# A change to a kernel

A Trainium2 kernel in Tile. Each change is traced through the code before it is run; then its result is given, and at the end why.

## The inputs

From the reference program:

~~~python
D_MODEL = 1024
BATCH = 1
SEQ = 1024
DEPTH = 1
CHUNK = 64
W_LRU = D_MODEL
LRU_HEADS = 16
LRU_HEAD_DIM = W_LRU // LRU_HEADS
CONV_WIDTH = 4
LRU_C = 8.0
W_POOL = D_MODEL
POOL_WINDOWS = (2, 4, 8, 16)
POOL_GROUPS = len(POOL_WINDOWS)
POOL_GROUP_DIM = W_POOL // POOL_GROUPS
LN_EPS = 1e-5
DEEPNORM_ALPHA = (2.0 * DEPTH) ** 0.25
DEEPNORM_BETA = (8.0 * DEPTH) ** -0.25
IN_WIDTH = 2 * W_LRU + 2 * W_POOL + 2 * D_MODEL
kernel_name = "hybrid_rglru_multiscale_pool_gated"
_drawn_inputs = setup_inputs
def setup_inputs(seed: int = 0) -> dict:
    key = jax.random.key(seed)
    ks = jax.random.split(key, 20)
    f32 = jnp.float32
    x = jax.random.normal(ks[0], (BATCH, SEQ, D_MODEL), f32)
    w_in = jax.random.normal(ks[1], (DEPTH, D_MODEL, IN_WIDTH), f32) * D_MODEL ** -0.5
    b_in = 0.01 * jax.random.normal(ks[2], (DEPTH, IN_WIDTH), f32)
    conv_w = jax.random.normal(ks[3], (DEPTH, CONV_WIDTH, W_LRU), f32) * CONV_WIDTH ** -0.5
    conv_b = 0.01 * jax.random.normal(ks[4], (DEPTH, W_LRU), f32)
    w_rgate = jax.random.normal(ks[5], (DEPTH, LRU_HEADS, LRU_HEAD_DIM, LRU_HEAD_DIM), f32) * LRU_HEAD_DIM ** -0.5
    b_rgate = 0.01 * jax.random.normal(ks[6], (DEPTH, W_LRU), f32)
    w_igate = jax.random.normal(ks[7], (DEPTH, LRU_HEADS, LRU_HEAD_DIM, LRU_HEAD_DIM), f32) * LRU_HEAD_DIM ** -0.5
    b_igate = 0.01 * jax.random.normal(ks[8], (DEPTH, W_LRU), f32)
    a_c = jax.random.uniform(ks[9], (DEPTH, W_LRU), f32, 0.9, 0.999)
    sig = a_c ** (1.0 / LRU_C)
    lru_lambda = jnp.log(sig) - jnp.log1p(-sig)
    w_pool = jax.random.normal(ks[10], (DEPTH, POOL_GROUPS, POOL_GROUP_DIM, POOL_GROUP_DIM), f32) * POOL_GROUP_DIM ** -0.5
    b_pool = 0.01 * jax.random.normal(ks[11], (DEPTH, W_POOL), f32)
    pool_scale = 1.0 + 0.1 * jax.random.normal(ks[12], (DEPTH, W_POOL), f32)
    w_proj_a = jax.random.normal(ks[13], (DEPTH, W_LRU, D_MODEL), f32) * (W_LRU ** -0.5 * DEEPNORM_BETA)
    w_proj_b = jax.random.normal(ks[14], (DEPTH, W_POOL, D_MODEL), f32) * (W_POOL ** -0.5 * DEEPNORM_BETA)
    w_out = jax.random.normal(ks[15], (DEPTH, D_MODEL, D_MODEL), f32) * (D_MODEL ** -0.5 * DEEPNORM_BETA)
    b_out = 0.01 * jax.random.normal(ks[16], (DEPTH, D_MODEL), f32)
    ln_gain = 1.0 + 0.02 * jax.random.normal(ks[17], (DEPTH, D_MODEL), f32)
    ln_bias = 0.02 * jax.random.normal(ks[18], (DEPTH, D_MODEL), f32)
    return {"x": x, "w_in": w_in, "b_in": b_in, "conv_w": conv_w, "conv_b": conv_b,
            "w_rgate": w_rgate, "b_rgate": b_rgate, "w_igate": w_igate, "b_igate": b_igate,
            "lru_lambda": lru_lambda, "w_pool": w_pool, "b_pool": b_pool, "pool_scale": pool_scale,
            "w_proj_a": w_proj_a, "w_proj_b": w_proj_b, "w_out": w_out, "b_out": b_out,
            "ln_gain": ln_gain, "ln_bias": ln_bias}
def setup_inputs(seed=0):
    import zlib
    import numpy as np
    out = dict(_drawn_inputs(seed))
    spreads = {}
    factors = {'b_in': 8.0,
     'conv_b': 8.0,
     'w_rgate': 2.686,
     'b_rgate': 200.0,
     'b_igate': 200.0,
     'b_pool': 8.0,
     'pool_scale': 6.966,
     'b_out': 6.838,
     'ln_gain': 23.812,
     'ln_bias': 24.028}
    for name, (base, spread) in spreads.items():
        noise = np.random.default_rng([zlib.crc32(name.encode()), seed]).standard_normal(out[name].shape)
        drawn = base * np.exp(spread * noise) if base else spread * noise
        out[name] = __import__('jax').numpy.asarray(drawn.astype(out[name].dtype))
    for name, factor in factors.items():
        out[name] = (out[name] * factor).astype(out[name].dtype)
    return out
~~~

## The kernel

This version passes the check below. Parts that the changes do not touch are left out, as marked.

~~~python
import re
from contextlib import ExitStack, contextmanager
import numpy as np
from numpy.lib.stride_tricks import as_strided
import concourse.bass as bass
import concourse.tile as tile
from concourse import mybir
from concourse._compat import with_exitstack
F32 = mybir.dt.float32
F32R = mybir.dt.float32r
AF = mybir.ActivationFunctionType
ALU = mybir.AluOpType
P = 128
S = 1024
D = 1024
NK = D // P
H = 512
ALPHA = 2.0 ** 0.25
LRU_C = 8.0
EPS = 1e-5
WINDOWS = (2, 4, 8, 16)
PAD = 16
WARM = 8
NW = 10
NR = 4
NWORK = 10
BANDWIDTH = {"SP": 270e3, "POOL": 120e3}
LATEST = 40.0
SWITCH = 4.0
HOLD = 0.3
LEAD = 25.0
POOL3 = 3
SOON = 2.0
SHORT = ("ps", "e")
SHORT_LATEST = 1.0
AHEAD_OF = {"k": 6, "e": 2, "gr": 1, "x": 2}
C_BIN = 0
C_CONVB = 48
C_CONVW = 56
C_BR = 88
C_BI = 96
C_LAM = 104
C_BP = 112
C_PS = 120
NPC = 128
class Ref:
    def __init__(self, tile_, v, chain=()):
        self.tile, self.v, self.chain = tile_, v, chain
    @property
    def shape(self):
        return self.v.shape
    def _view(self, v, name, *a, **k):
        return Ref(self.tile, v, self.chain + ((name, a, k),))
    def __getitem__(self, key):
        return self._view(self.v[key], "__getitem__", key)
    def bitcast(self, dt):
        return self._view(self.v, "bitcast", dt)
    def unsqueeze(self, i):
        return self._view(np.expand_dims(self.v, i), "unsqueeze", i)
    def to_broadcast(self, shape):
        return self._view(np.broadcast_to(self.v, shape), "to_broadcast", shape)
# ... lines 62 to 85 left out
    def offset(self):
        return self.v.__array_interface__["data"][0] - Ref.base.__array_interface__["data"][0]
    def region(self):
        f = self.tile.width
        r0, c0 = divmod(self.offset(), f)
        rn, bits = 0, 1 << c0
        for n, st in sorted(zip(self.v.shape, self.v.strides), key=lambda x: x[1]):
            if st >= f:
                rn += (n - 1) * (st // f)
            elif st and n > 1:
                one, bits = bits, 0
                for k in range(n):
                    bits |= one << k * st
        return r0, r0 + rn, bits
    def place(self):
        t = self.tile.placed()
        for name, a, k in self.chain:
            t = getattr(t, name)(*a, **k)
        return t
class Slot:
    def __init__(self, pool, shape, dt, tag, name):
        self.pool, self.args, self.tag, self.name = pool, (list(shape), dt), tag, name
        self.width = shape[-1] if pool.dram else int(np.prod(shape[1:]))
        self.rows = int(np.prod(shape)) // self.width
        self.real, self.users, self.writes, self.reads = None, [], [], []
        self.held, self.left, self.end = False, 0, 0.0
    def placed(self):
        if self.real is None:
            self.real = self.pool.real.tile(*self.args, tag=self.tag or self.name, name=self.name)
        return self.real
class Pool:
    def __init__(self, real, bufs, dram):
        self.real, self.bufs, self.dram = real, bufs, dram
        self.tags = {}
    def tile(self, shape, dt, tag=None, name=None):
        t = Slot(self, shape, dt, tag, name)
        strides = np.cumprod([1] + list(shape[:0:-1]))[::-1]
        return Ref(t, as_strided(Ref.base, shape, strides))
class Task:
    __slots__ = ("i", "eng", "op", "args", "kw", "outs", "ins", "deps", "users", "time", "wait", "table", "due",
                 "start", "end", "left", "ready", "chain", "dma", "new", "late")
class Plan:
    TABLES = {AF.Sigmoid: {"sig"}, AF.Tanh: {"sig", "exp", "silu"}, AF.Exp: {"exp"}, AF.Sqrt: {"sqrt"}, AF.Silu: {"silu"}}
    def __init__(self, tc):
        self.tc, self.tasks, self.chained, self.last, self.late = tc, [], [set()], {}, LATEST
        for name, eng in (("tensor", "PE"), ("vector", "DVE"), ("scalar", "ACT"), ("gpsimd", "POOL"), ("sync", "SP")):
            setattr(self, name, Engine(self, name, eng))
    @contextmanager
    def in_order(self, *engines):
        self.chained.append(set(engines))
        yield
        self.chained.pop()
    @contextmanager
    def within(self, us):
        self.late, late = us, self.late
        yield
        self.late = late
    def add(self, name, eng, op, args, kw):
        t = Task()
        t.late = self.late
        t.i, t.eng, t.op, t.args, t.kw = len(self.tasks), eng, (name, op), args, kw
        refs = [a for a in list(args) + list(kw.values()) if isinstance(a, Ref)]
        out = args[0]
        t.outs = [out] if isinstance(out, Ref) else []
        t.ins = refs[1:] if t.outs else refs
        t.deps, t.users, t.new = set(), [], []
        add = kw.get("accum_op") is not None or (op == "matmul" and not kw.get("start"))
        for refs, write in ((t.ins, False), (t.outs, True)):
            for r in refs:
                s = r.tile
                if t.i not in s.users[-1:]:
                    s.users.append(t.i)
                a0, a1, b = g = r.region()
                for old in ((s.writes, s.reads) if write else (s.writes,)):
                    for (c0, c1, d), j in old:
                        if j != t.i and c0 <= a1 and a0 <= c1 and d & b:
                            t.deps.add(j)
                if write:
                    for old in (s.writes, s.reads):
                        old[:] = [x for x in old if not (a0 <= x[0][0] and x[0][1] <= a1 and x[0][2] & b == x[0][2])]
                (s.writes if write else s.reads).append((g, t.i))
                if write and s.tag and not s.pool.dram:
                    t.new.append(s)
        t.chain = self.last.get(eng) if eng in ("PE", "POOL") or any(eng in c for c in self.chained) else None
        self.last[eng] = t.i
        self.cost(t, add)
        self.tasks.append(t)
    def cost(self, t, add):
        name, op = t.op
# ... lines 175 to 177 left out
        if op == "dma_start":
            size = 4 * int(np.prod(out.shape))
            t.dma = size / BANDWIDTH[t.eng]
            t.time = 1.05 if t.eng == "POOL" else 0.07
            t.wait = t.time + 1.9 + t.dma
        elif t.eng == "PE":
            rows = t.args[1].shape[0]
            t.time = (n / 2400 + 0.016) * (0.5 if rows < P else 1.0)
            t.wait = t.time + 0.2
        elif t.eng == "ACT":
            func = t.args[2] if op == "activation" else None
            t.table = self.TABLES.get(func)
            t.time = 0.105 + n * 0.00093 if op == "activation" and func is not AF.Identity else 0.12 + n * 0.00083
            t.wait = t.time + 0.14
        elif t.eng == "DVE":
            if op == "tensor_tensor_scan":
                t.time = 0.06 + n * 0.0021
            elif op in ("tensor_scalar", "memset"):
                t.time = 0.07 + n * (0.00076 if out.tile.name.startswith("xc") else 0.00054)
            elif op == "bn_stats":
                t.time = 0.56
            elif op == "scalar_tensor_tensor" and isinstance(t.args[2], Ref) and n == S:
                t.time = 1.30
            else:
                t.time = 0.065 + n * 0.001045
            t.wait = t.time + 0.14
        else:
            t.time = 0.15 + n * 0.002
            t.wait = t.time + 0.1
    def order(self):
        T = self.tasks
        for t in T:
            for j in t.deps:
                T[j].users.append(t.i)
        clock, pos = 1.5, []
        ideal = {}
        for t in T:
            if t.eng == "PE":
                ideal[t.i] = clock
                clock += t.time
            pos.append(clock)
        for t in reversed(T):
            short = t.eng != "PE" and any(r.tile.tag in SHORT for r in t.ins)
            t.due = ideal.get(t.i, pos[t.i] + (SHORT_LATEST if short else t.late))
            for u in t.users:
                t.due = min(t.due, T[u].due - t.wait)
        tags = {}
        for t in T:
            t.left, t.ready, t.start = len(t.deps), 0.0, None
            for s in t.new:
                if s.left == 0:
                    s.left = len(s.users)
                    tags.setdefault(s.tag, ([0.0] * s.pool.bufs, []))[1].append(s)
        free = {e: 0.0 for e in ("PE", "DVE", "ACT", "POOL", "SP")}
        waiting = {e: [] for e in free}
        pe = [t for t in T if t.eng == "PE"]
        state = {"table": None, "SP": 0.0, "POOL": 0.0, "pe": 0}
        def slots(t, now, commit=False):
            when = now
            for s in t.new:
                if not s.held:
                    times, queue = tags[s.tag]
                    ahead = queue.index(s)
                    if ahead >= AHEAD_OF.get(s.tag, 1) or len(times) <= ahead:
                        return None
                    when = max(when, sorted(times)[ahead])
                    if commit:
                        s.held = True
                        queue.remove(s)
                        times.remove(max((x for x in times if x <= now), default=min(times)))
            return when
        def begin(t, now):
            slots(t, now, True)
            if t.table and state["table"] not in t.table:
                now += 1.29
                state["table"] = min(t.table)
            t.start = now
            free[t.eng] = now + t.time
            if t.dma:
                state[t.eng] = max(now + t.time + 1.2, state[t.eng]) + t.dma
                t.end = state[t.eng] + 0.7
            else:
                t.end = now + t.wait
            for u in t.users:
                u = T[u]
                u.left -= 1
                u.ready = max(u.ready, now + t.time if u.eng == t.eng and not t.dma else t.end)
                if u.left == 0 and u.eng != "PE":
                    waiting[u.eng].append(u)
            for r in {x.tile: x for x in t.outs + t.ins}:
                r.left -= 1
                r.end = max(r.end, t.end)
                if r.left == 0 and r.tag and not r.pool.dram:
                    tags[r.tag][0].append(r.end)
        for t in T:
            if t.left == 0 and t.eng != "PE":
                waiting[t.eng].append(t)
        now, done = 0.0, 0
        while done < len(T):
            moved = True
            while moved:
                moved = False
                while state["pe"] < len(pe) and pe[state["pe"]].left == 0:
                    t = pe[state["pe"]]
                    when = slots(t, max(free["PE"], t.ready))
# ... lines 283 to 323 left out
            if done < len(T):
                if not times:
                    raise RuntimeError("stuck at %.1f: %s" % (now, [(t.op, t.args[0].tile.name if isinstance(t.args[0], Ref) else "", t.i) for e in waiting for t in waiting[e]][:20] + [[(k, len(v[0]), [s.name for s in v[1][:3]]) for k, v in tags.items()], T[pe[state["pe"]].i].args[0].tile.name]))
                now = min(times)
        return sorted(T, key=lambda t: (t.start, t.i))
    def emit(self):
        order = self.order()
        nc = self.tc.nc
        with self.tc.manual_schedule():
            for t in order:
                a = [x.place() if isinstance(x, Ref) else x for x in t.args]
                k = {n: x.place() if isinstance(x, Ref) else x for n, x in t.kw.items()}
                getattr(getattr(nc, t.op[0]), t.op[1])(*a, **k)
class Engine:
    def __init__(self, plan, name, eng):
        self.plan, self.name, self.eng = plan, name, eng
    def __getattr__(self, op):
        return lambda *a, **k: self.plan.add(self.name, self.eng, op, a, k)
@with_exitstack
def layer_kernel(ctx: ExitStack, tc: tile.TileContext, xq, x, w_in, par, wg, w_pool, wpa, wpb, w_out, rows, out):
    nc = Plan(tc)
    def pool(name, bufs, space=None):
        kw = {} if space is None else {"space": space}
        return Pool(ctx.enter_context(tc.tile_pool(name=name, bufs=bufs, **kw)), bufs, space is bass.MemoryType.DRAM)
    const = pool("const", 1)
# ... lines 349 to 356 left out
    def xt(name, dt=F32R, shape=(P, 2, H)):
        return xpool.tile(list(shape), dt, tag="x", name=name)
    def wt(name, dt=F32R, shape=(P, 2, H)):
        return wpool.tile(list(shape), dt, tag="w", name=name)
    def rt(name, dt=F32, shape=(P, 2, H)):
        return rpool.tile(list(shape), dt, tag="r", name=name)
    def kt(name, dt=F32, w=S):
        return kpool.tile([P, w], dt, tag="k", name=name)
    def et(name):
        return epool.tile([P, H], F32, tag="e", name=name)
    def bank(name):
        return psum.tile([P, H], F32, tag="ps", name=name)
    HALF = [slice(0, H), slice(H, S)]
    V, A = nc.vector, nc.scalar
    par_sb = const.tile([P, NPC], F32, name="par_sb")
    def pcol(base, c):
        return par_sb[:, base + c:base + c + 1]
    def split(raw, hi, lo):
        A.copy(hi, raw)
        V.tensor_tensor(lo, raw, hi.bitcast(F32), ALU.subtract)
    def passes(ps, w, m, first, last):
        (wh, wl), (mh, ml) = w, m
        for i, (a, b) in enumerate(((wh, mh), (wh, ml), (wl, mh))):
            nc.tensor.matmul(ps, a, b, start=first and i == 0, stop=last and i == 2, skip_group_check=True)
    KQ = 4
    class Weights:
        def __init__(self, name, w1, w2):
            self.name, self.out, self.tiles = name, {}, {}
            self.ra, self.rb = rt(f"ra_{name}"), rt(f"rb_{name}")
            nc.sync.dma_start(self.ra, w1)
            nc.sync.dma_start(self.rb, w2)
        def pair(self, tag, js):
            hi, lo = self.tiles[tag] = wt(f"{tag}h_{self.name}"), wt(f"{tag}l_{self.name}")
            for i, j in enumerate(js):
                self.out[j] = (hi[:, i, :], lo[:, i, :])
            return hi, lo
        def split(self, tag, raw, js):
            split(raw, *self.pair(tag, js))
        def sums75(self, t=None):
            self.sb = self.rb if t is None else t
            V.tensor_tensor(self.sb[:, 1, :], self.rb[:, 0, :], self.rb[:, 1, :], ALU.add)
            V.tensor_tensor(self.sb[:, 0, :], self.ra[:, 0, :], self.rb[:, 0, :], ALU.add)
        def sums63(self, t=None):
            self.sa = self.ra if t is None else t
            V.tensor_tensor(self.sa[:, 0, :], self.sb[:, 1, :], self.ra[:, 0, :], ALU.add)
            V.tensor_tensor(self.sa[:, 1, :], self.sa[:, 0, :], self.ra[:, 1, :], ALU.add)
        def split4(self):
            hl = wt(f"wd_{self.name}")
            split(self.rb[:, 1, :], hl[:, 0, :], hl[:, 1, :])
            self.out[4] = (hl[:, 0, :], hl[:, 1, :])
        def step(self, js):
            if js == "12":
                self.split("wa", self.ra, (1, 2))
            elif js == "75":
                self.sums75()
                self.split("wb", self.sb, (7, 5))
            elif js == "63":
                self.sums63()
                self.split("wc", self.sa, (6, 3))
            elif js == "63 apart":
                self.sums63(rt(f"sa_{self.name}"))
                self.split("wc", self.sa, (6, 3))
            else:
                self.split4()
    def product(ps, w, X, j, first, last):
        for q in range(KQ):
            sl = slice(q * P, (q + 1) * P)
            passes(ps, (w[j][0][:, sl], w[j][1][:, sl]), X[j][q], first and q == 0, last and q == KQ - 1)
    class Group:
        def __init__(self, name, w, X, *takes):
            self.name, self.w, self.X, self.takes = name, w, X, takes
        def mul(self, ps, j, first, last):
            product(ps, self.w, self.X, j, first, last)
        def copied(self, n, ps):
            t = et(f"{n}_{self.name}")
            A.copy(t, ps)
            return t
        def take(self, i, *args):
            self.takes[i](*args)
        def m1(self):
            self.a = bank(f"a_{self.name}")
            self.mul(self.a, 1, True, False)
            self.t1 = self.copied("m1", self.a)
        def m2(self):
            e = bank(f"e_{self.name}")
            self.mul(e, 2, True, True)
            self.take(0, e, self.t1)
        def m6(self):
            self.mul(self.a, 6, False, False)
            self.u2 = self.copied("u2", self.a)
        def m7(self):
            self.c = bank(f"c_{self.name}")
            self.mul(self.c, 7, True, False)
            self.t7 = self.copied("m7", self.c)
        def m5(self):
            self.mul(self.a, 5, False, False)
            self.take(3, self.a, self.t7)
        def m4(self):
            self.mul(self.c, 4, False, True)
            self.take(2, self.c, self.u2)
        def m3(self):
            self.mul(self.a, 3, False, True)
            self.take(1, self.a)
        def sums(self, between):
            self.m7()
            between()
            self.a = bank(f"a_{self.name}")
            self.mul(self.a, 6, True, False)
            self.u2 = self.copied("u2", self.a)
            self.m4()
            self.m5()
        def rest1(self):
            b = bank(f"b_{self.name}")
            self.mul(b, 1, True, True)
            self.t1 = self.copied("m1", b)
            self.takes[4](self.t1)
        def rest3(self):
            self.mul(self.a, 3, False, True)
            self.take(1, self.a, self.t1)
    XA, ZA, XB, ZB, GA, GB = (8 * i for i in range(6))
    order = [("G", 0)]
    for c in range(6):
        order += [("A", c), ("G", c + 1)]
    order += [("A", 6), ("G", 7), ("A", 7)] + [("B", c) for c in range(NK)]
    def blocks_of(kind, c):
        if kind == "A":
            return XA + c, ZA + c
        if kind == "B":
            return XB + c, ZB + c
        sec = GA if c < 4 else GB
        return sec + c % 4, sec + c % 4 + 4
    def weights_steps(i):
        kind, c = order[i]
        n1, n2 = blocks_of(kind, c)
        return Weights(f"{kind}{c}", w_in[n1], w_in[n2])
    def load_group(i):
        w = weights_steps(i)
        for js in ("4", "75", "63 apart", "12") if i >= len(order) - 2 else ("12", "4", "75", "63"):
            w.step(js)
        return w.out
    gw = {}
    def load_g(c):
        raw = gpool.tile([P, P], F32, tag="gr", name=f"gr{c}")
        hi = gpool.tile([P, P], F32R, tag="gh", name=f"gh{c}")
        lo = gpool.tile([P, P], F32R, tag="gl", name=f"gl{c}")
        nc.sync.dma_start(raw, wg[c])
        split(raw, hi, lo)
        gw[c] = hi, lo
    HEAD = [slice(0, 64), slice(64, 128)]
    LO, HI = HEAD
    sc_a = const.tile([P, 8], F32, name="sc_a")
    sc_t = const.tile([P, 8], F32, name="sc_t")
    nps = const.tile([P, 8], F32, name="nps")
    def both(t, m1):
        for sl in HALF:
            V.tensor_tensor(t[:, sl], t[:, sl], m1, ALU.add)
    y_d = {n: dram.tile([NK, P, S], F32, tag=f"y{n}", name=f"y{n}") for n in "ab"}
    def negative(c):
        return HALF[1 if c < KQ else 0]
    def store_y(n, c, y):
        nc.sync.dma_start(y_d[n][c], y)
    jobs = []
    pace = const.tile([P, 32], F32, name="pace")
    paced = const.tile([P, 32], F32, name="paced")
    def run_jobs(n, i=None, t=None):
        if jobs and i is not None:
            A.copy(pace[:, i:i + 1], t[:, 0:1])
            nc.gpsimd.tensor_copy(paced[:, i:i + 1], pace[:, i:i + 1])
        for _ in range(min(n, len(jobs))):
            jobs.pop(0)()
    def add_to(t, u):
        nc.gpsimd.dma_start(t, u, accum_op=ALU.add, max_dma_last_dim=2048)
    def summed(name, *terms):
        t = dram.tile([KQ, P, H], F32, tag=name, name=name)
        jobs.append(lambda: nc.gpsimd.dma_start(t, terms[0]))
        for u in terms[1:]:
            jobs.append(lambda: add_to(t, u))
        return t
    def weight_sums(n, w):
        a11, a12, a21, a22 = (w[KQ * i:KQ * i + KQ, :, KQ * k:KQ * k + KQ, :].rearrange("n p k m -> n p (k m)")
                              for i in range(2) for k in range(2))
        p1 = summed(f"p1{n}", a21, a22)
        p3 = summed(f"p3{n}", a11, a21)
        p2 = summed(f"p2{n}", a11, p1)
        src["w", n] = {1: a11, 2: a12, 4: a22, 5: p1, 6: p2, 7: p3, 3: summed(f"p4{n}", a12, p2)}
    def input_sums1(n):
        b11, b12 = (y_d[n][0:KQ, :, sl] for sl in HALF)
        t1 = summed(f"t1{n}", b11, b12)
        src["x", n] = {1: b11, 5: t1, 7: summed(f"t3{n}", b12), 6: summed(f"t2{n}", t1), 4: summed(f"t4{n}", t1)}
    def input_sums2(n):
        b21, b22 = (y_d[n][KQ:, :, sl] for sl in HALF)
        for j, u in ((6, b22), (7, b22), (4, b22), (4, b21)):
            jobs.append(lambda j=j, u=u: add_to(src["x", n][j], u))
        src["x", n].update({2: b21, 3: b22})
    src = {}
    def a_outputs(c):
        xp, zt = kt(f"xp{c}", w=S + 3), kt(f"z{c}")
        V.memset(xp[:, 0:3], 0.0)
        def c11(ps, m1):
            V.scalar_tensor_tensor(xp[:, 3:3 + H], ps, pcol(C_BIN + XA, c), m1, ALU.add, ALU.add)
        def c12(ps, rest=None):
            if rest is None:
                A.activation(xp[:, 3 + H:], ps, AF.Identity, bias=pcol(C_BIN + XA, c))
            else:
                V.scalar_tensor_tensor(xp[:, 3 + H:], ps, pcol(C_BIN + XA, c), rest, ALU.add, ALU.add)
        def c21(ps, u2):
            V.tensor_tensor(zt[:, HALF[0]], ps, u2, ALU.add)
        def c22(ps, m7):
            V.tensor_tensor(zt[:, HALF[1]], ps, m7, ALU.add)
        def c2(m1):
            both(zt, m1)
        return (xp, zt), (c11, c12, c21, c22, c2)
    def a_front(c, xp, zt):
        xc = kt(f"xc{c}")
        V.tensor_scalar(xc, xp[:, 0:S], pcol(C_CONVW, 4 * c), pcol(C_CONVB, c), ALU.mult, ALU.add)
        for j in range(1, 4):
            V.scalar_tensor_tensor(xc, xp[:, j:j + S], pcol(C_CONVW, 4 * c + j), xc, ALU.mult, ALU.add)
        xh, xl = kt(f"xch{c}", F32R), kt(f"xcl{c}", F32R)
        split(xc, xh, xl)
        A.activation(zt, zt, AF.Silu, bias=pcol(C_BIN + ZA, c), scale=-1.0)
        return xc, xh, xl
    def a_gates(c, xc, xh, xl, sz):
        gh, gl = gw[c]
        if c + 1 < NK:
            load_g(c + 1)
        r, i = kt(f"r{c}"), kt(f"i{c}")
        for h in range(2):
            pg = [bank(f"ps_g{c}_{h}_{n}") for n in range(2)]
            for k, (w, m) in enumerate(((gh, xh), (gh, xl), (gl, xh))):
                for n in range(2):
                    nc.tensor.matmul(pg[n], w[HEAD[n], :], m[HEAD[n], HALF[h]], start=k == 0, stop=k == 2)
            for t, half, ps, s, cb in ((r, LO, pg[0], LO, C_BR), (r, HI, pg[1], HI, C_BR),
                                       (i, LO, pg[0], HI, C_BI), (i, HI, pg[1], LO, C_BI)):
                A.activation(t[half, HALF[h]], ps[s], AF.Sigmoid, bias=par_sb[s, cb + c:cb + c + 1])
        a = kt(f"a{c}")
        A.activation(a, r, AF.Exp, scale=sc_a[:, c:c + 1])
        t = r
        A.activation(t, r, AF.Tanh, scale=sc_t[:, c:c + 1])
        V.tensor_tensor(i, i, xc, ALU.mult)
        V.scalar_tensor_tensor(i, a, 1.0, i, ALU.add, ALU.mult)
        V.scalar_tensor_tensor(a, a, 1.0, t, ALU.add, ALU.mult)
        V.tensor_scalar(a, a, -1.0, 1.0, ALU.mult, ALU.add)
        A.activation(t, t, AF.Sqrt)
        V.tensor_tensor(i, i, t, ALU.mult)
        hs = t
        V.tensor_tensor_scan(hs, a, i, 0.0, ALU.mult, ALU.add)
        V.tensor_tensor(hs, hs, sz, ALU.mult)
        A.mul(hs[:, negative(c)], hs[:, negative(c)], -1.0)
        store_y("a", c, hs)
        if c == KQ - 1:
            input_sums1("a")
        elif c == NK - 1:
            input_sums2("a")
    sg_d = {sec: dram.tile([NK, P, S], F32, tag=f"sg{sec}", name=f"sg{sec}") for sec in (GA, GB)}
    def g_outputs(sec, d):
        t = [kt(f"sg{sec}_{d + 4 * i}") for i in range(2)]
        def done(i, h, src, scale):
            A.activation(t[i][:, HALF[h]], src, AF.Sigmoid, bias=pcol(C_BIN + sec, d + 4 * i), scale=scale)
        def c11(ps, m1):
            V.tensor_tensor(t[0][:, HALF[0]], ps, m1, ALU.add)
        def c12(ps, rest=None):
            if rest is not None:
                V.tensor_tensor(rest, ps, rest, ALU.add)
                ps = rest
            done(0, 1, ps, 1.0)
        def c21(ps, u2):
            V.tensor_tensor(t[1][:, HALF[0]], ps, u2, ALU.add)
        def c22(ps, m7):
            V.tensor_tensor(t[1][:, HALF[1]], ps, m7, ALU.add)
        def store(i):
            nc.sync.dma_start(sg_d[sec][d + 4 * i], t[i])
        def finish():
            done(0, 0, t[0][:, HALF[0]], 1.0)
            store(0)
            A.activation(t[1], t[1], AF.Sigmoid, bias=pcol(C_BIN + sec, d + 4), scale=-1.0)
            store(1)
        def plain(i, ps):
            for h in range(2):
                done(i, h, ps[h], 1.0)
            store(i)
        def c2(m1):
            both(t[1], m1)
        finish.plain = plain
        return finish, (c11, c12, c21, c22, c2)
    rcnt = const.tile([P, PAD], F32, name="rcnt")
    for t in range(PAD):
        nc.gpsimd.memset(rcnt[:, t:t + 1], 1.0 / (t + 1))
    mixed = [None] * NK
    szb = [None] * NK
    def b_outputs(c):
        xp, zt = kt(f"xbp{c}", w=S + PAD), kt(f"zb{c}")
        V.memset(xp[:, 0:PAD], 0.0)
        def c11(ps, m1):
            V.scalar_tensor_tensor(xp[:, PAD:PAD + H], ps, pcol(C_BIN + XB, c), m1, ALU.add, ALU.add)
        def c12(ps, rest=None):
            if rest is None:
                A.activation(xp[:, PAD + H:], ps, AF.Identity, bias=pcol(C_BIN + XB, c))
            else:
                V.scalar_tensor_tensor(xp[:, PAD + H:], ps, pcol(C_BIN + XB, c), rest, ALU.add, ALU.add)
        def c21(ps, u2):
            V.tensor_tensor(zt[:, HALF[0]], ps, u2, ALU.add)
        def c22(ps, m7):
            V.tensor_tensor(zt[:, HALF[1]], ps, m7, ALU.add)
        def c2(m1):
            both(zt, m1)
        return (xp, zt), (c11, c12, c21, c22, c2)
    def b_front(c, xp, zt):
        win = WINDOWS[c // 2]
        cur, step, lo = xp, 1, 0
        n = 0
        while step < win:
            nxt = kt(f"sum{n}_{c}", w=S + PAD)
            lo += step
            V.tensor_tensor(nxt[:, lo:], cur[:, lo:], cur[:, lo - step:S + PAD - step], ALU.add)
            cur, step, n = nxt, step * 2, n + 1
            yield
        m = cur[:, PAD:]
        e = win - 1
        V.tensor_tensor(m[:, 0:e], m[:, 0:e], rcnt[:, 0:e], ALU.mult)
        V.tensor_tensor(m[:, 0:e], m[:, 0:e], xp[:, PAD:PAD + e], ALU.subtract)
        V.scalar_tensor_tensor(m[:, e:], m[:, e:], 1.0 / win, xp[:, PAD + e:], ALU.mult, ALU.subtract)
        yield
        mh, ml = kt(f"mixh{c}", F32R), kt(f"mixl{c}", F32R)
        split(m, mh, ml)
        mixed[c] = (mh, ml)
        A.activation(zt, zt, AF.Silu, bias=pcol(C_BIN + ZB, c), scale=-1.0)
        szb[c] = zt
    wp = {}
    def load_wp(g):
        raw = epool.tile([P, 2, 2 * P], F32, tag="e", name=f"wpr{g}")
        hl = wt(f"wp{g}")
        nc.sync.dma_start(raw, w_pool[g].rearrange("(k p) d -> p k d", p=P))
        r2 = raw.rearrange("p k d -> p (k d)")
        split(r2, hl[:, 0, :], hl[:, 1, :])
        wp[g] = hl
    def b_pool(g):
        hl = wp[g]
        for m in range(2):
            c = 2 * g + m
            y = szb[c]
            for h in range(2):
                ps = bank(f"ps_pool{c}_{h}")
                for k in range(2):
                    sl = slice(k * 2 * P + m * P, k * 2 * P + (m + 1) * P)
                    mh, ml = mixed[2 * g + k]
                    passes(ps, (hl[:, 0, sl], hl[:, 1, sl]), (mh[:, HALF[h]], ml[:, HALF[h]]), k == 0, k == 1)
                V.scalar_tensor_tensor(y[:, HALF[h]], ps, pcol(C_BP, c), y[:, HALF[h]], ALU.add, ALU.mult)
            for sl in HALF:
                A.mul(y[:, sl], y[:, sl], nps[:, c:c + 1] if sl == negative(c) else pcol(C_PS, c))
            store_y("b", c, y)
        if g == 1:
            input_sums1("b")
    begin = ctx.enter_context(ExitStack())
    pass
    warm = kt("warm", F32R, H)
    V.memset(warm.bitcast(F32), 0.0)
    psw = bank("ps_warm")
    for i in range(WARM):
        nc.tensor.matmul(psw, warm[:, 0:P], warm, start=True, stop=True)
    first = blocks_of(*order[0])
    wr, wh, wl = [[f(f"{t}{n}") for n in range(2)] for t, f in
                  (("w0r", lambda n: wt(n, F32)), ("w0h", wt), ("w0l", wt))]
    xr = [[kt(f"xr{q}_{i}", F32) for i in range(2)] for q in range(KQ)]
    x13 = [[xt(f"x13{t}{q}") for t in "hl"] for q in range(KQ)]
    x2 = [xt(f"x2_{q}") for q in range(KQ)]
    xb = [xt(f"xb_{q}") for q in range(KQ)]
    def w0_part(t, n, a, b):
        return t[n].rearrange("p h (k m) -> p h k m", m=P)[:, :, a:b, :]
    def dma_w0(n, a, b):
        nc.sync.dma_start(w0_part(wr, n, a, b), w_in[first[n]].rearrange("p (h k) m -> p h k m", h=2)[:, :, a:b, :])
    def split_w0(n, a, b):
        split(*(w0_part(t, n, a, b) for t in (wr, wh, wl)))
    def dma_x(q, i, sl=slice(0, S)):
        nc.sync.dma_start(xr[q][i][:, sl], xq[q, i][:, sl])
    def quarter(q, kh, h):
        if kh == h:
            return x13[q][0][:, kh, :], x13[q][1][:, kh, :]
        t = x2[q] if kh else xb[q]
        return t[:, 0, :], t[:, 1, :]
    raws = {(0, 0): (0, 0), (1, 1): (0, 1), (0, 1): (1, 0), (1, 0): (1, 1)}
    def split_x(q, kh, h):
        i, p = raws[kh, h]
        split(xr[q][i][:, HALF[p]], *quarter(q, kh, h))
    ps0 = [[bank(f"ps_s{n}_{h}") for h in range(2)] for n in range(2)]
    def mm0(q, kh, h, n):
        sl = slice(q * P, (q + 1) * P)
        passes(ps0[n][h], (wh[n][:, kh, sl], wl[n][:, kh, sl]), quarter(q, kh, h),
               q == 0 and kh == h, q == KQ - 1 and kh != h)
    dma_w0(0, 0, 1)
    dma_x(0, 0, HALF[0])
    dma_w0(1, 0, 1)
    dma_x(0, 0, HALF[1])
    dma_x(0, 1, HALF[0])
    dma_x(0, 1, HALF[1])
    dma_w0(0, 1, KQ)
    dma_x(1, 0)
    dma_w0(1, 1, KQ)
    dma_x(1, 1)
    for q in range(2, KQ):
        dma_x(q, 0)
        dma_x(q, 1)
    nc.sync.dma_start(par_sb, par)
    X = {j: [None] * KQ for j in range(1, 8)}
    t13, t24 = [None] * KQ, [None] * KQ
    for q in range(KQ):
        X[1][q], X[2][q], X[3][q] = quarter(q, 0, 0), quarter(q, 1, 0), quarter(q, 1, 1)
    x57 = [[xt(f"x57{t}{q}") for t in "hl"] for q in range(KQ)]
    x64 = [[xt(f"x64{t}{q}") for t in "hl"] for q in range(KQ)]
    for q in range(KQ):
        for i, (a, b) in enumerate(((5, 6), (7, 4))):
            X[a][q] = (x57[q][0][:, i, :], x57[q][1][:, i, :])
            X[b][q] = (x64[q][0][:, i, :], x64[q][1][:, i, :])
    def hi(raw, t):
        A.copy(t, raw)
    def lo(raw, t, u):
        V.tensor_tensor(u, raw, t.bitcast(F32), ALU.subtract)
    def sum57(q):
        t13[q] = xt(f"t13_{q}", F32)
        r = xr[q][0].rearrange("p (i s) -> p i s", i=2)
        V.tensor_tensor(t13[q], r, xr[q][1][:, HALF[0]].unsqueeze(1).to_broadcast((P, 2, H)), ALU.subtract)
    def hi57(q):
        hi(t13[q], x57[q][0])
    def lo57(q):
        lo(t13[q], *x57[q])
    def sum6(q):
        t24[q] = wt(f"t24_{q}", F32)
        V.scalar_tensor_tensor(t24[q][:, 0, :], t13[q][:, 0, :], -1.0, xr[q][0][:, HALF[1]], ALU.mult, ALU.subtract)
    def sum4(q):
        V.scalar_tensor_tensor(t24[q][:, 1, :], t24[q][:, 0, :], -1.0, xr[q][1][:, HALF[1]], ALU.mult, ALU.subtract)
    def hi64(q, i):
        hi(t24[q][:, i, :], x64[q][0][:, i, :])
    def lo64(q, i):
        lo(t24[q][:, i, :], *(t[:, i, :] for t in x64[q]))
    def parts(q, between=None):
        r = xr[q][0].rearrange("p (i s) -> p i s", i=2)
        todo = [(r, *x13[q])] + [(xr[q][raws[p][0]][:, HALF[raws[p][1]]], *quarter(q, *p)) for p in ((0, 1), (1, 0))]
        if between is not None:
            split(*todo.pop(0))
            between()
        for raw, t, u in todo:
            hi(raw, t)
        for raw, t, u in todo:
            lo(raw, t, u)
        for kh, h in ((0, 0), (1, 1), (0, 1), (1, 0)):
            for n in range(2):
                mm0(q, kh, h, n)
    def each(f, qs, *a):
        for q in qs:
            f(q, *a)
# ... lines 806 to 809 left out
        if kh == h == 0:
            split_w0(1, 0, 1)
        mm0(0, kh, h, 1)
    split_w0(0, 1, KQ)
    parts(1, lambda: split_w0(1, 1, KQ))
    w = weights_steps(1)
    lower, upper = (0, 1), (2, 3)
    each(sum57, lower)
    parts(2)
    each(hi57, lower)
    each(lo57, lower)
    parts(3)
    hi(w.ra, w.pair("wa", (1, 2))[0])
    each(sum57, upper)
    lo(w.ra, *w.tiles["wa"])
    w.sums75(wt("sb_A0", F32))
    w.sums63()
    each(hi57, upper)
    each(lo57, upper)
    w.split("wb", w.sb, (7, 5))
    w.split("wc", w.sa, (6, 3))
    each(sum6, lower)
    each(sum6, upper)
    outs = g_outputs(GA, 0)[0]
    tiles0, takes0 = a_outputs(0)
    g = Group("A0", w.out, X, *takes0)
    f5 = bank("f_A0")
    each(hi64, lower, 0)
    g.m1()
    g.m2()
    outs.plain(0, ps0[0])
    g.mul(f5, 5, True, False)
    t5 = g.copied("m5", f5)
    outs.plain(1, ps0[1])
    each(lo64, lower, 0)
    w.split4()
    g.m7()
    g.mul(f5, 3, False, True)
    each(hi64, upper, 0)
    each(lo64, upper, 0)
    V.tensor_tensor(t5, t5, g.t7, ALU.add)
    each(sum4, lower)
    each(hi64, lower, 1)
    each(lo64, lower, 1)
    each(sum4, upper)
    g.m6()
    each(hi64, upper, 1)
    each(lo64, upper, 1)
    g.take(1, f5, g.u2)
    g.take(3, g.a, t5)
    g.m4()
    begin.close()
    lam = par_sb[:, C_LAM:C_LAM + 8]
    sp = const.tile([P, 8], F32, name="sp")
    y = const.tile([P, 8], F32, name="sp_y")
    z = const.tile([P, 8], F32, name="sp_z")
    z2 = const.tile([P, 8], F32, name="sp_z2")
    acc = const.tile([P, 8], F32, name="sp_acc")
    nl = const.tile([P, 8], F32, name="sp_nl")
    nc.vector.tensor_scalar(nl, lam, -1.0, None, ALU.mult)
    nc.vector.tensor_tensor(y, lam, nl, ALU.min)
    nc.scalar.activation(y, y, AF.Exp)
    nc.vector.tensor_scalar(z, y, 2.0, None, ALU.add)
    nc.vector.reciprocal(z, z)
    nc.vector.tensor_tensor(z, z, y, ALU.mult)
    nc.vector.tensor_tensor(z2, z, z, ALU.mult)
    nc.vector.memset(acc, 2.0 / 19.0)
    for n in range(17, 0, -2):
        nc.vector.tensor_tensor(acc, acc, z2, ALU.mult)
        nc.vector.tensor_scalar(acc, acc, 2.0 / n, None, ALU.add)
    nc.vector.tensor_tensor(acc, acc, z, ALU.mult)
    nc.vector.scalar_tensor_tensor(sp, nl, 0.0, acc, ALU.max, ALU.add)
    nc.vector.tensor_scalar(nps, par_sb[:, C_PS:C_PS + 8], -1.0, None, ALU.mult)
    nc.vector.tensor_scalar(sc_a, sp, -LRU_C, None, ALU.mult)
    nc.vector.tensor_scalar(sc_t, sp, 0.5 * LRU_C, None, ALU.mult)
    load_g(0)
    prev_m3 = prev_end = None
    due, last, ends, W = {}, [], [], {}
    weight_sums("a", wpa)
    weight_sums("b", wpb)
    for i in range(1, len(order)):
        kind, c = order[i]
        if i + 1 < len(order):
            W[i + 1] = load_group(i + 1)
        if kind == "B" and c % 2 == 1:
            load_wp(c // 2)
        if i == 1:
            tiles = tiles0
        elif kind == "A":
            tiles, takes = a_outputs(c)
        elif kind == "B":
            tiles, takes = b_outputs(c)
        else:
            finish, takes = g_outputs(GA if c < 4 else GB, c % 4)
        if i > 1:
            g = Group(f"{kind}{c}", W.pop(i), X, *takes)
        def between():
            for f in due.pop(i, []):
                f()
            if prev_m3:
                prev_m3()
            if prev_end:
                prev_end()
        if i == 1:
            prev_m3 = None
        elif i >= len(order) - 2:
            g.sums(between)
            prev_m3 = None
            last.append(g)
        else:
            g.m1()
            g.m2()
            g.m7()
            between()
            g.m6()
            g.m4()
            g.m5()
            prev_m3 = g.m3
        if i >= 2:
            run_jobs(1 if kind == "A" else 2, i, g.t7)
        if kind == "A":
            def prev_end(c=c, tiles=tiles, i=i):
                front = a_front(c, *tiles)
                due.setdefault(i + 2, []).append(lambda: a_gates(c, *front, tiles[1]))
        elif kind == "B":
            def prev_end(c=c, tiles=tiles, i=i):
                for _ in b_front(c, *tiles):
                    pass
                if c % 2 == 1:
                    due.setdefault(i + 2, []).append(lambda: b_pool(c // 2))
        else:
            prev_end = finish
        if i >= len(order) - 2:
            ends.append((c, *tiles))
            prev_end = None
    merge = ctx.enter_context(ExitStack())
    steps = [("a", j) for j in (1, 2, 6, 5, 3, 7, 4)] + [("b", j) for j in (1, 2, 6, 7, 5, 4, 3)]
    KEEP = {"a": {6: 0, 5: 1}, "b": {6: 0, 7: 1}}
    ops, sgs = {}, {}
    def load(i, t):
        if i >= len(steps):
            return
        n, j = steps[i]
        for k in range(2):
            raw = (rt if t == "x" else wt)(f"{t}{n}{j}r{k}", F32)
            nc.sync.dma_start(raw, src[t, n][j][2 * k:2 * k + 2].rearrange("g p c -> p g c"))
            ops.setdefault(i, []).append((raw,))
    def cast(i, k):
        if i >= len(steps):
            return
        raw, = ops[i][k]
        high, low = ops[i][k] = [xt(f"o{p}{i}_{k}") for p in "hl"]
        if k >= 2 and steps[i][1] in (2, 6):
            A.mul(high, raw, -1.0)
            V.scalar_tensor_tensor(low, raw, -1.0, high.bitcast(F32), ALU.mult, ALU.subtract)
        else:
            split(raw, high, low)
    DONE = {("a", 2): (0, 0), ("a", 7): (KQ, 1), ("a", 4): (KQ, 0), ("a", 3): (0, 1),
            ("b", 2): (0, 0), ("b", 5): (KQ, 1), ("b", 4): (KQ, 0), ("b", 3): (0, 1)}
    def load_sg(i):
        if i >= len(steps) or steps[i] not in DONE:
            return
        n, j = steps[i]
        d, h = DONE[n, j]
        sgs[i] = []
        for k in range(2):
            t = xt(f"sgl{n}{j}_{k}", F32)
            nc.sync.dma_start(t, sg_d[GA if n == "a" else GB][d + 2 * k:d + 2 * k + 2, :, HALF[h]].rearrange("g p c -> p g c"))
            sgs[i] += [t[:, 0, :], t[:, 1, :]]
    sums, mh, ml = {}, {}, {}
    HOMES = {2: (kt, kt), 5: (kt, xt), 4: (xt, rt), 3: (xt, xt)}
    def of(t, d, h):
        return t[d // 2, h][:, d % 2, :]
    def split_m(j, d, h):
        if d % 2 == 0:
            for k, t in enumerate((mh, ml)):
                f = HOMES[j][k]
                t[d // 2, h] = f(f"m{k}{d}{h}", F32R) if f is not kt else f(f"m{k}{d}{h}", F32R).rearrange("p (g s) -> p g s", g=2)
        sign = 1.0 if d < KQ else -1.0
        A.mul(of(mh, d, h), of(sums, d, h), sign)
        V.scalar_tensor_tensor(of(ml, d, h), of(sums, d, h), sign, of(mh, d, h).bitcast(F32), ALU.mult, ALU.subtract)
    wo = {}
    raw_wo = {}
    def load_wo(e, p):
        raw_wo[e, p] = kt(f"wor{e}_{p}").rearrange("p (k n) -> p k n", k=2)
        nc.sync.dma_start(raw_wo[e, p], w_out[2 * p * P:2 * (p + 1) * P, e * H:(e + 1) * H].rearrange("(k p) n -> p k n", p=P))
    def cast_wo(e, p):
        h, l = ((wt if e == 0 else xt)(f"wo{t}{e}_{p}") for t in "hl")
        split(raw_wo.pop((e, p)), h, l)
        for k in range(2):
            wo[e, 2 * p + k] = (h[:, k, :], l[:, k, :])
    for i in range(2):
        for t in "xw":
            load(i, t)
    parts6 = [getattr(g, f) for f in ("rest1", "m2", "rest3") for g in last]
    for k, f in enumerate(parts6):
        f()
        if k >= 2:
            cast(0, k - 2)
    def fronts():
        for e in ends:
            yield from b_front(*e)
    for _ in fronts():
        pass
    CASTS = [("b", 1, 1), ("b", 1, 3), ("b", 6, 1), ("b", 7, 1)]
    for i, (n, j) in enumerate(steps):
# ... lines 1016 to 1024 left out
        X_, W_ = ([(hi_[:, k, :], lo_[:, k, :]) for hi_, lo_ in ops[i][o:o + 2] for k in range(2)] for o in (0, 2))
# ... lines 1026 to 1078 left out
    for s in range(NK):
# ... lines 1080 to 1083 left out
        stats.append(const.tile([P, 4 if s == NK - 1 else 2, 6], F32, name=f"stats{s}"))
    eps = const.tile([P, 1], F32, name="eps")
    nc.gpsimd.memset(eps, EPS)
    def o_mm(ps, s, e, ks, sl=slice(0, H)):
        for k in ks:
            wh, wl = (w[:, sl] for w in wo[e, k])
            h, c = divmod(s * P, H)
            a, b = (of(t, k, h)[:, c:c + P] for t in (mh, ml))
            for i, (l, r) in enumerate(((a, wh), (a, wl), (b, wh))):
                nc.tensor.matmul(ps, l, r, start=(k == 0 and i == 0), stop=(k == NK - 1 and i == 2))
    def o_evac(ps, s, lo, hi):
        w = D // stats[s].shape[1]
        nc.vector.tensor_tensor(zt[s][:, lo:hi], ps, zt[s][:, lo:hi], ALU.add)
        for c in range(lo, hi, w):
            nc.vector.bn_stats(stats[s][:, c // w, :], zt[s][:, c:c + w])
    def o_norm(s):
        mv = const.tile([P, 2], F32, name=f"mv{s}")
        sd = const.tile([P, 1], F32, name=f"sd{s}")
        nc.vector.bn_aggr(mv, stats[s])
        nc.scalar.activation(sd, mv[:, 1:2], AF.Sqrt, bias=eps)
        sls = [slice(e * H, (e + 1) * H) for e in range(2)]
        for sl in sls:
            nc.vector.scalar_tensor_tensor(zt[s][:, sl], zt[s][:, sl], mv[:, 0:1], g_row[:, sl], ALU.subtract, ALU.mult)
        nc.vector.reciprocal(sd, sd)
        for sl in sls:
            nc.vector.scalar_tensor_tensor(zt[s][:, sl], zt[s][:, sl], sd, be_row[:, sl], ALU.mult, ALU.add)
            nc.sync.dma_start(out[s * P:(s + 1) * P, sl], zt[s][:, sl])
# ... lines 1111 to 1126 left out
def kernel(x, w_in, b_in, conv_w, conv_b, w_rgate, b_rgate, w_igate, b_igate, lru_lambda, w_pool, b_pool,
# ... lines 1128 to 1133 left out
    def blocks(w):
        w = np.asarray(w)
        return np.ascontiguousarray(w.reshape(NK, P, -1, P).transpose(2, 1, 0, 3))
    def cols(v):
        return np.asarray(v).reshape(-1, P).T
# ... lines 1139 to 1166 left out
    args = [nc.dram_tensor(f"in_{n}", a.shape, mybir.dt.from_np(a.dtype), kind="ExternalInput").ap()
            for n, a in arrays.items()]
    o = nc.dram_tensor("out_0", (S, D), F32, kind="ExternalOutput")
# ... lines 1170 to 1174 left out
~~~

## The check

Each version is built for the chip and then run in the instruction-level simulator with its race detector on. The run must end, and the outputs must be finite and agree with the reference within bounds. A version can fail by a data race, a semaphore race, a deadlock, NaN or inf, wrong values, a read of memory that it has not written, or a refusal by the build. The simulator fills memory that was never written with NaN and refuses most reads of bytes that still belong to an earlier tile. Tile gives a tile its slot at its first write; tiles of one tag take their slots in the order in which the code first writes them, while other ready work may be reordered; a deadlock over slots is found when the kernel is built. The race detector takes semaphore waits and drains, with what follows from them, as order. Queue order serves between TensorE's matmuls and transposes, except in the row-tile case below; on another engine it does not order a compute instruction's write after an earlier compute instruction's read, whatever the distance. It also counts as data races, when nothing orders them, two engines on one PSUM bank and 32-partition quadrant, reads included; two matmuls from different row tiles of one tiling mode into one bank and quadrant; and two Pool instructions in which different Q7 cores both read or both write the same 16 partitions, the cores being counted from each operand's start partition. A wait on an engine's compute instruction covers its earlier compute instructions. Most reads of SBUF or PSUM bytes last written under another tensor's name are refused, padding included.

## Change 1, to the kernel above

~~~diff
--- before.py
+++ after.py
@@ -200,6 +200,8 @@
                 t.time = 1.30
             else:
                 t.time = 0.065 + n * 0.001045
+            if n < 64:
+                t.time = 0.2
             t.wait = t.time + 0.14
         else:
             t.time = 0.15 + n * 0.002
@@ -457,13 +459,14 @@
         def m3(self):
             self.mul(self.a, 3, False, True)
             self.take(1, self.a)
-        def sums(self, between):
+        def sums(self, between, heads):
             self.m7()
             between()
             self.a = bank(f"a_{self.name}")
             self.mul(self.a, 6, True, False)
             self.u2 = self.copied("u2", self.a)
             self.m4()
+            heads()
             self.m5()
         def rest1(self):
             b = bank(f"b_{self.name}")
@@ -489,9 +492,9 @@
         kind, c = order[i]
         n1, n2 = blocks_of(kind, c)
         return Weights(f"{kind}{c}", w_in[n1], w_in[n2])
-    def load_group(i):
-        w = weights_steps(i)
-        for js in ("4", "75", "63 apart", "12") if i >= len(order) - 2 else ("12", "4", "75", "63"):
+    def load_group(i, w=None, todo=("12", "4", "75", "63")):
+        w = w or weights_steps(i)
+        for js in ("4", "75", "63 apart", "12") if i >= len(order) - 2 else todo:
             w.step(js)
         return w.out
     gw = {}
@@ -706,6 +709,28 @@
             store_y("b", c, y)
         if g == 1:
             input_sums1("b")
+    lam = par_sb[:, C_LAM:C_LAM + 8]
+    sp, m, nl, y, z, z2, acc = (const.tile([P, 8], F32, name=n)
+                                for n in ("sp", "sp_m", "sp_nl", "sp_y", "sp_z", "sp_z2", "sp_acc"))
+    def softplus():
+        g = nc.gpsimd
+        V.scalar_tensor_tensor(m, lam, -1.0, lam, ALU.mult, ALU.min)
+        A.activation(y, m, AF.Exp)
+        g.tensor_tensor(nl, lam, m, ALU.add)
+        g.tensor_scalar(z, y, 2.0, None, ALU.add)
+        V.reciprocal(z, z)
+        g.tensor_tensor(z, z, y, ALU.mult)
+        g.tensor_tensor(z2, z, z, ALU.mult)
+        g.tensor_scalar(acc, z2, 2.0 / 19.0, 2.0 / 17.0, ALU.mult, ALU.add)
+        for n in range(15, 0, -2):
+            g.tensor_tensor(acc, acc, z2, ALU.mult)
+            g.tensor_scalar(acc, acc, 2.0 / n, None, ALU.add)
+        g.tensor_tensor(acc, acc, z, ALU.mult)
+        g.tensor_scalar(nl, nl, -0.5, None, ALU.mult)
+        g.tensor_tensor(sp, nl, acc, ALU.add)
+        g.tensor_scalar(nps, par_sb[:, C_PS:C_PS + 8], -1.0, None, ALU.mult)
+        g.tensor_scalar(sc_a, sp, -LRU_C, None, ALU.mult)
+        g.tensor_scalar(sc_t, sp, 0.5 * LRU_C, None, ALU.mult)
     begin = ctx.enter_context(ExitStack())
     pass
     warm = kt("warm", F32R, H)
@@ -756,6 +781,7 @@
         dma_x(q, 0)
         dma_x(q, 1)
     nc.sync.dma_start(par_sb, par)
+    softplus()
     X = {j: [None] * KQ for j in range(1, 8)}
     t13, t24 = [None] * KQ, [None] * KQ
     for q in range(KQ):
@@ -828,6 +854,8 @@
     each(lo57, upper)
     w.split("wb", w.sb, (7, 5))
     w.split("wc", w.sa, (6, 3))
+    w_next = weights_steps(2)
+    w_next.step("12")
     each(sum6, lower)
     each(sum6, upper)
     outs = g_outputs(GA, 0)[0]
@@ -852,44 +880,26 @@
     each(hi64, lower, 1)
     each(lo64, lower, 1)
     each(sum4, upper)
-    g.m6()
     each(hi64, upper, 1)
     each(lo64, upper, 1)
-    g.take(1, f5, g.u2)
-    g.take(3, g.a, t5)
-    g.m4()
     begin.close()
-    lam = par_sb[:, C_LAM:C_LAM + 8]
-    sp = const.tile([P, 8], F32, name="sp")
-    y = const.tile([P, 8], F32, name="sp_y")
-    z = const.tile([P, 8], F32, name="sp_z")
-    z2 = const.tile([P, 8], F32, name="sp_z2")
-    acc = const.tile([P, 8], F32, name="sp_acc")
-    nl = const.tile([P, 8], F32, name="sp_nl")
-    nc.vector.tensor_scalar(nl, lam, -1.0, None, ALU.mult)
-    nc.vector.tensor_tensor(y, lam, nl, ALU.min)
-    nc.scalar.activation(y, y, AF.Exp)
-    nc.vector.tensor_scalar(z, y, 2.0, None, ALU.add)
-    nc.vector.reciprocal(z, z)
-    nc.vector.tensor_tensor(z, z, y, ALU.mult)
-    nc.vector.tensor_tensor(z2, z, z, ALU.mult)
-    nc.vector.memset(acc, 2.0 / 19.0)
-    for n in range(17, 0, -2):
-        nc.vector.tensor_tensor(acc, acc, z2, ALU.mult)
-        nc.vector.tensor_scalar(acc, acc, 2.0 / n, None, ALU.add)
-    nc.vector.tensor_tensor(acc, acc, z, ALU.mult)
-    nc.vector.scalar_tensor_tensor(sp, nl, 0.0, acc, ALU.max, ALU.add)
-    nc.vector.tensor_scalar(nps, par_sb[:, C_PS:C_PS + 8], -1.0, None, ALU.mult)
-    nc.vector.tensor_scalar(sc_a, sp, -LRU_C, None, ALU.mult)
-    nc.vector.tensor_scalar(sc_t, sp, 0.5 * LRU_C, None, ALU.mult)
+    def first_rest(g=g):
+        g.m6()
+        g.take(1, f5, g.u2)
+        g.take(3, g.a, t5)
+        yield
+        g.m4()
+        yield
     load_g(0)
     prev_m3 = prev_end = None
-    due, last, ends, W = {}, [], [], {}
+    due, pools, last, ends, W = {}, {}, [], [], {}
     weight_sums("a", wpa)
     weight_sums("b", wpb)
     for i in range(1, len(order)):
         kind, c = order[i]
-        if i + 1 < len(order):
+        if i == 1:
+            W[2] = load_group(2, w_next, ("4", "75", "63"))
+        elif i + 1 < len(order):
             W[i + 1] = load_group(i + 1)
         if kind == "B" and c % 2 == 1:
             load_wp(c // 2)
@@ -903,26 +913,35 @@
             finish, takes = g_outputs(GA if c < 4 else GB, c % 4)
         if i > 1:
             g = Group(f"{kind}{c}", W.pop(i), X, *takes)
+        def heads(at=pools):
+            for f in at.pop(i, []):
+                f()
         def between():
-            for f in due.pop(i, []):
-                f()
+            heads(due)
             if prev_m3:
                 prev_m3()
-            if prev_end:
+            if prev_end and i > 2:
                 prev_end()
         if i == 1:
             prev_m3 = None
         elif i >= len(order) - 2:
-            g.sums(between)
+            g.sums(between, heads)
             prev_m3 = None
             last.append(g)
         else:
             g.m1()
             g.m2()
+            if i == 2:
+                rest = first_rest()
+                next(rest)
             g.m7()
             between()
             g.m6()
+            if i == 2:
+                next(rest)
+                prev_end()
             g.m4()
+            heads()
             g.m5()
             prev_m3 = g.m3
         if i >= 2:
@@ -936,7 +955,7 @@
                 for _ in b_front(c, *tiles):
                     pass
                 if c % 2 == 1:
-                    due.setdefault(i + 2, []).append(lambda: b_pool(c // 2))
+                    pools.setdefault(i + 2, []).append(lambda: b_pool(c // 2))
         else:
             prev_end = finish
         if i >= len(order) - 2:
~~~

### Trace

1. Hunks in order.
 - `cost`: DVE tasks with `n < 64` get `t.time = 0.2`. This alters planning times, and with them possibly the order in which `emit` issues the tasks.
 - `sums(self, between, heads)`: `heads()` sits between `m4` and `m5`.
 - `load_group(i, w=None, todo=...)`: accepts a started `Weights` and a step list.
 - `softplus()`: seven const tiles `[P, 8]`, most arithmetic on GpSimd; called right after the `par_sb` DMA.
 - `w_next = weights_steps(2)` and step "12" move ahead of `sum6`: tags "r" and "w".
 - A0's `m6`, takes 1 and 3, and `m4` move into the generator `first_rest`; the old softplus block goes.
 - Loop: `W[2]` is finished from `w_next`; `pools` is split from `due`; `heads` and `between` change; `i == 2` gets special calls.
 - `b_pool` is registered in `pools` instead of `due`.

2. Does `softplus` compute the same numbers? Old: `max(-lam, 0) + log1p(exp(-|lam|))`. New: `(lam * -1) min lam` is -|lam|, and `y` is its exponential. `nl = lam + m` is 2·min(lam, 0), and times -0.5 it is max(-lam, 0). `z = y / (2 + y)`. The old series began with 2/19, then multiplied by `z2` and added 2/17; the new first instruction does that in one, and `range(15, 0, -2)` gives 15 to 1. Equal up to rounding.

3. Are the operands legal and written before being read? Every tile is SBUF fp32 starting at partition 0, so GpSimd never meets PSUM, and the two-SBUF-input DVE instruction has one quadrant. `lam` is a view of `par_sb`, whose DMA is recorded just before `softplus()`; `add` finds that write and makes a dependency. `m`, `y`, `z`, `z2`, `acc` and `nl` are each written first under their own name. `nps`, `sc_a` and `sc_t` are const tiles allocated earlier; their readers in `a_gates` and `b_pool` are recorded later.

4. Neighbours on Pool: consecutive dependent GpSimd instructions read what the previous one wrote. The Trainium skill's GPSIMD page says a read by a different core of a previous instruction's output needs a wait. Here each operand starts at partition 0, so core k reads only its own 16 partitions, and Tile derives waits from tile accesses in any case. Ahead on the queue stand the `rcnt` memsets; the DMA jobs come behind. Nothing in the chain waits on a later Pool job.

5. Is a name overwritten? `m`, `y`, `z`, `acc` are bound in `layer_kernel` before the call, and between definition and call no printed line rebinds them. `a_gates`, `b_front`, `b_pool` and `passes` have locals or parameters of those names. `g = nc.gpsimd` is local to `softplus`. Seven const tiles instead of six is negligible growth.

6. `load_group(2, w_next, ("4","75","63"))`: step "12" read unmodified `ra` earlier. Step "4" reads `rb[:, 1]` before "75" overwrites `rb`, and "63" overwrites `ra` after "12". The order equals the old default. `w or ...` works, since `Weights` defines no length. `W.pop(2)` finds the entry set at `i == 1`.

7. Tag "r" has NR = 4: `ra_A0`, `rb_A0`, `ra_G1`, `rb_G1` fill it. `ra_A1` at i = 2 needs A0's to go: `wc` split and `split4` release them, on ACT and DVE. Closed.

8. Tag "w", NW = 10, at the start. After parts(3) the six `w0` tiles go. Then wa(2), sb, wb(2), wc(2), G1's wa(2), t24 ×4, wd. Can t24 starve with the two extra tiles ahead? PE order is A0 m1, m2 (frees wa), f5 with 5 and m7 (frees wb), none needing t24. Left are wc 2, G1 wa 2, t24 4, wd 1 = 9. After G1's m1 and m2 and A0's m6, what stays is wd_A0 and t24, with G1's wd, wb, wc coming in: 1 + 4 + 5 = 10 at most, and t24 drains without PE. No cycle.

9. `first_rest` by hand at i = 2. `g=g` binds A0. PE: G1 m1, m2; first `next`: A0 m6 adds into `a_A0` (opened by m1, own bank), u2 copied, take 1 reads `f5`, take 3 reads `a_A0` and `t5`. G1 m7, m6; second `next`: A0 m4 into `c_A0`, then `c21` with u2. Then `prev_end()` calls `a_front(0)`, after both `xp` and `zt` are whole. The formulas are unchanged. `between` at i = 2 skips `prev_end` by `i > 2`, so it runs once. `a_gates(0)` goes to `due[3]` and is popped at i = 3.

10. Banks in that stretch: `f5`, `a_A0`, `c_A0`, `a_G1`, `e_G1`, `c_G1` are six at once; `ps0` was read by `outs.plain` recorded before. The `psum` bufs line is left out, but the passing start itself holds warm-up, four `ps0`, `f_A0`, `a_A0`, `e_A0` in overlapping sequence. No two open groups share a bank, so no flag clears another's bits.

11. Tag "e": when `u2_G1` is copied, `u2_A0` and `m7_G1` are held, so three slots. The bufs line is left out. The passing code at i = 19 has `wpr1`, `m7` and `u2` competing likewise, with `wpr1` able to stand until its w slot comes, though that tile may be delayed. This does not settle the count but gives no failure.

12. `pools`: B0..B7 are i = 16..23. B1's end runs at 18 and registers 19; B3's at 20 registers 21; B5's at 22 registers 23. `heads()` pops 19 and 21 in the regular branch and 23 in `sums`. None is lost; `c` is the default argument of `prev_end`.

13. Does the later `b_pool` starve "w"? At i = 23 before `heads`: wa_B6 2 and wc_B6 2 (used in rest1, m2, rest3), wp2 1, and B7's wd 1, wb 2, wc 2 = 10 of 10. `wa_B7` comes last in the "4, 75, 63 apart, 12" order; its first tile waits until m4 frees wd, and its second until b_pool(2) frees `wp2`. Thus m7, m6, m4 and then b_pool(2) all run. Tight, but it closes. At i = 21, wp1 with wc of B4 and B5's tiles is at most 10, with wa freed first.

14. Tag "k" at i = 23: mixed 4 and 5 (4 tiles), zb4, zb5, xbp6, zb6, xbp7, zb7 = 10. The bufs line is left out; NWORK = 10 fits if it is that. At i = 19 `b_front(2)` may wait for a slot, yet b_pool(0) itself allocates no "k" tile; its matmuls and in-place writes proceed and free six. No cycle.

15. Banks in `sums` at 23: `a_B6`, `a_B7` open, `c_B7` read by c21, then four pool banks: seven. m5 afterwards adds to `a_B7` with `first` False, and no other matmul starts in that bank.

16. Weighing: formulas and data owners are kept. The riskiest new access is the exact fill of ten "w" slots with `wp2` held past m4 at i = 23, closed by `wa_B7` coming last in the step order. The remaining doubt is an unseen pool size leading to a slot deadlock. The forecast is that the version passes.

Verdict before the run: it passes the check (chance of passing: 83 in 100).

### Result

The version passed the check.

## Why change 1 passed

A near version read memory that it had not written, or went out of bounds:

~~~text
RuntimeError: Attempt to read data for sbuf tensor z0_564 (id: 103) accessed memory that's potentially conflicting with
  - xr2_0_111 (line 114, id: 15)
~~~

From that version to this one:

~~~diff
--- before.py
+++ after.py
@@ -921,5 +921,5 @@
             if prev_m3:
                 prev_m3()
-            if prev_end:
+            if prev_end and i > 2:
                 prev_end()
         if i == 1:
@@ -940,4 +940,5 @@
             if i == 2:
                 next(rest)
+                prev_end()
             g.m4()
             heads()
@@ -949,8 +950,5 @@
             def prev_end(c=c, tiles=tiles, i=i):
                 front = a_front(c, *tiles)
-                def gates():
-                    with nc.within(LATEST if c < NK - 1 else 20.0):
-                        a_gates(c, *front, tiles[1])
-                due.setdefault(i + 2, []).append(gates)
+                due.setdefault(i + 2, []).append(lambda: a_gates(c, *front, tiles[1]))
         elif kind == "B":
             def prev_end(c=c, tiles=tiles, i=i):
~~~

The fragile place is A0's delayed tail. `zt` of A0 (`z0`) is filled in two parts: `g.take(3, g.a, t5)` runs `c22`, which writes the second half, before the first `yield`. `g.m4()` runs `c21`, which writes the first half, before the second. `a_front` then applies `A.activation(zt, zt, AF.Silu, ...)` to all of `zt`.

At i = 2 the order is first `next(rest)`, `g.m7()`, `between()`, `g.m6()`, second `next(rest)`. `if prev_end and i > 2:` stops `between()` from calling A0's `prev_end`, and the `prev_end()` after the second `next(rest)` calls it once both halves are written.

The near version had only `if prev_end:` and no later call. Its Silu was recorded before `c21`, and `add` makes a task depend only on tasks recorded before it, so nothing made it wait for the first half. The message fits: a read of `z0_564` met bytes of `xr2_0_111`, the slot's likely earlier tenant. It does not name the reading instruction, but the Silu is the only printed read of `zt` that the near version records before `c21`. The deciding rule is the checker's: most reads of bytes last written under another tensor's name are refused, and this one was. The `within` change in `gates` concerns planning deadlines and does not explain the message.

On a chip. No chip run of this version is shown, and a pass in the simulator leaves that open.

The trace in hindsight. The forecast was right. Step 9 decided it: `a_front(0)` runs "after both `xp` and `zt` are whole", and the skip leaves one call. That is exactly the order whose absence the near version shows.



Steps 10, 11 and 14 rested on pool sizes in left-out lines. The pass settles those doubts for this build only: the slots for "ps", "e" and "k" sufficed, as did the ten for "w" in steps 8 and 13. Step 13 does not mention `wp3`, loaded at i = 23, but its first write follows that of `wa_B7`, so the count of ten before `heads` stands.

To carry over. When part of a group's evacuation is deferred into a generator, check that every consumer of the whole tile is recorded after the last deferred write, since this planner makes a read depend only on earlier-recorded writes.
